# A change to a kernel

A Trainium2 kernel in Tile. Each change is traced through the code before it is run; then its result is given, and at the end why.

## The inputs

From the reference program:

~~~python
D_MODEL = 2048
BATCH = 1
SEQ = 512
DEPTH = 2
N_MIXERS = 2
N_ATTN_LAYERS = (DEPTH + 1) // 2
N_RWKV_LAYERS = DEPTH // 2
N_VRES_LAYERS = max(N_RWKV_LAYERS - 1, 0)
DA_HEAD_DIM = 128
DA_VALUE_DIM = 2 * DA_HEAD_DIM
DA_HEADS = D_MODEL // DA_VALUE_DIM
DA_WIDTH = DA_HEADS * DA_VALUE_DIM
DA_IN_COLS = 4 * DA_WIDTH
ROPE_THETA = 10000.0
Q_BLOCK = 128
RW_HEAD_DIM = 64
RW_HEADS = D_MODEL // RW_HEAD_DIM
RW_WIDTH = RW_HEADS * RW_HEAD_DIM
DECAY_RANK = max(32, int(round(1.8 * D_MODEL ** 0.5 / 32)) * 32)
ICLR_RANK = max(32, int(round(1.8 * D_MODEL ** 0.5 / 32)) * 32)
VRES_RANK = max(32, int(round(1.3 * D_MODEL ** 0.5 / 32)) * 32)
RW_IN_COLS = 4 * RW_WIDTH + DECAY_RANK + ICLR_RANK
RW_SPLITS = [RW_WIDTH, 2 * RW_WIDTH, 3 * RW_WIDTH, 4 * RW_WIDTH, 4 * RW_WIDTH + DECAY_RANK]
GN_EPS = 64e-5
NORM_EPS = 1e-6
kernel_name = "hybrid_diffattn_rwkv7_interleaved"
F32 = jnp.float32
~~~

The reference program's inputs, by name, type and shape:

~~~text
x: float32 [1, 512, 2048]
positions: int32 [1, 512]
norm_w: float32 [2, 2048]
da_w_in: float32 [1, 2048, 8192]
da_q_gain: float32 [1, 128]
da_k_gain: float32 [1, 128]
da_lam_q1: float32 [1, 128]
da_lam_k1: float32 [1, 128]
da_lam_q2: float32 [1, 128]
da_lam_k2: float32 [1, 128]
da_subln_w: float32 [1, 256]
da_w_out: float32 [1, 2048, 2048]
rw_w_in: float32 [1, 2048, 8384]
rw_mu: float32 [1, 8384]
rw_w0: float32 [1, 2048]
rw_decay_up: float32 [1, 96, 2048]
rw_a0: float32 [1, 2048]
rw_iclr_up: float32 [1, 96, 2048]
rw_k_k: float32 [1, 2048]
rw_k_a: float32 [1, 2048]
rw_r_k: float32 [1, 32, 64]
rw_gn_w: float32 [1, 2048]
rw_gn_b: float32 [1, 2048]
rw_w_out: float32 [1, 2048, 2048]
rw_vres_down: float32 [0, 2048, 64]
rw_vres_mu: float32 [0, 64]
rw_v0: float32 [0, 2048]
rw_vres_up: float32 [0, 64, 2048]
~~~

## The kernel

This version passes the check below. Parts that the changes do not touch are left out, as marked.

~~~python
import math
from contextlib import ExitStack
import numpy as np
import concourse.bacc as _bacc
import concourse.bass as bass
import concourse.tile as tile
from concourse import mybir
from concourse._compat import with_exitstack
from concourse.bass_utils import run_bass_kernel_spmd
from concourse.masks import make_identity
F32 = mybir.dt.float32
F32R = mybir.dt.float32r
# ... lines 13 to 19 left out
P = 128
D = 2048
T = 512
KT = D // P
NT = T // P
NH = 8
# ... lines 26 to 30 left out
AHEAD, SCAN, SOLVE = 2000, 5000, 4000
# ... lines 32 to 51 left out
def load_w(g, raw, block, k0, ks, queue=None):
    with g.tc.issue_after(g.last) if g.last and not queue else ExitStack():
        ld = (queue or g.nc.sync).dma_start(out=raw[:, ks, :], in_=block[:, k0 + ks.start : k0 + ks.stop, :])
    g.last = ld.ins if g.last and not queue else g.last
# ... lines 56 to 62 left out
def split_w(g, block, kg, cols, k0, raw=None):
    nc = g.nc
    held = raw is not None and block is not None
    if raw is None:
        raw = g.wraw.tile([P, kg, cols], F32, name="wraw", tag="wraw")
        load_w(g, raw, block, k0, slice(0, kg))
    n = kg // 2
    his, los = [], []
    for k in range(0, kg, n):
        hi = g.wh.tile([P, n, cols], F32R, name="wh", tag="wh")
        lo = g.wl.tile([P, n, cols], F32R, name="wl", tag="wl")
        with ExitStack() as after:
            if held and k0 + k < 4:
                for ins in g.made[k0 + k - 1] if k0 + k else [g.made_prm]:
                    after.enter_context(g.tc.issue_after(ins))
            nc.scalar.copy(hi[:], raw[:, k : k + n])
            g.split = nc.vector.tensor_sub(lo[:], raw[:, k : k + n], hi[:].bitcast(F32)).ins
        his.append(hi)
        los.append(lo)
    return Halves(his, n), Halves(los, n)
# ... lines 83 to 88 left out
class Chain:
    def __init__(self, g, steps, delay=0, at=0, rank=SCAN):
        self.steps, self.wait, self.at, self.rank = steps, delay, at, rank
        g.chains.append(self)
    def step(self, g):
        with g.tc.high_priority(offset=self.rank):
# ... lines 95 to 99 left out
        if self.wait is None:
            g.chains.remove(self)
    def finish(self, g):
        while self.wait is not None:
            with g.tc.issue_after(g.m.ins):
                self.step(g)
class Solve:
# ... lines 107 to 110 left out
    def step(self, g, m=None):
        g.at = m
        with g.tc.high_priority(offset=SOLVE):
            self.wait = next(self.steps, None)
        if self.wait is None:
            g.solve = None
    def finish(self, g):
        while self.wait is not None:
            self.step(g)
# ... lines 120 to 132 left out
def unit_tok(g, aH, aL, block, cols, npp=NT, more=None, late=True):
# ... lines 134 to 136 left out
    KG = 1024 // cols
    m = None
    for k0 in range(0, KT, KG):
        raw, fine = g.first.pop(0) if g.first else (None, False)
# ... lines 141 to 157 left out
    for r0, n, ap in pieces:
# ... lines 159 to 163 left out
    ps = g.ps.tile([P, 512], F32, name="prp", tag="pa", bufs=2)
# ... lines 165 to 198 left out
    for i, nm in enumerate(("da_q_gain", "da_k_gain")):
# ... lines 200 to 258 left out
        with g.tc.high_priority(offset=AHEAD):
# ... lines 260 to 294 left out
def attention(g, h, qkT, qkL, sq, vg, gap, rows=None, yT=None):
    nc, w = g.nc, g.work
    V, VL, G = vg.V, vg.VL, vg.G
    blocks = [Ctx() for _ in range(NT)]
    def scores(t):
        b, N = blocks[t], (t + 1) * P
# ... lines 301 to 304 left out
        for c in range(2):
# ... lines 306 to 314 left out
            nc.scalar.activation(p_[:, :N], s[:, :N], AF.Exp, bias=nb[:, c : c + 1],
                                 scale=sq[:, t, c : c + 1], accum_out=sm[:, c : c + 1])
# ... lines 317 to 323 left out
    def turn(t):
        b, N = blocks[t], (t + 1) * P
# ... lines 326 to 328 left out
        b.at = w.tile([P, 512], F32R, name="at", tag="at", bufs=1)
# ... lines 330 to 378 left out
    g.rowsplit = b.ins
    return hh, hl
class Feed:
    def __init__(self, g, src, n, home, ring=8, first=(6, 4)):
        self.g, self.src, self.n, self.home, self.ring, self.raw, self.rows = g, src, n, home, ring, [], []
        self.load(first[0])
        self.split(first[1])
    def load(self, upto):
        for k in range(len(self.raw), min(upto, self.n)):
            self.raw.append(self.home(k))
            self.g.nc.sync.dma_start(out=self.raw[k], in_=self.src[k * P : (k + 1) * P, :])
# ... lines 390 to 402 left out
        self.pairs, self.i = pairs, i
    def __getitem__(self, k):
        return self.pairs[k][self.i]
KP = 8
GROUPS = ((0, 2), (2, 2), (4, 2), (6, 2))
LOW = {"BKT": 2, "VS": 2, "AR": 3, "BK": 1, "LT": 1, "SX": 3}
QH, VH = 0, 1
class Seven:
# ... lines 411 to 427 left out
        with self.g.tc.high_priority(offset=0):
            self.form_sums(i)
    def form_sums(self, i):
        g, k0 = self.g, GROUPS[i][0]
# ... lines 432 to 450 left out
    def fetch(self, raw, k0, half, h, add=False):
        n = raw.shape[1]
        src = self.win[h, half, :, k0 : k0 + n, :]
# ... lines 454 to 460 left out
        return self.g.tc.high_priority(offset=AHEAD)
    def raw(self, n, k0, half, h):
        with self.ahead:
            raw = self.g.wraw.tile([P, n, 512], F32, name="wraw", tag="wraw")[:]
# ... lines 465 to 484 left out
    def product(self, out, lhs, raw, then=None, first=True, end=True):
        for k, n in GROUPS:
            raws = raw(k, n)
            for i, w in enumerate(self.split(raws)):
                for t in range(2):
                    mm3(self.g.nc, out[t][:], *lhs(k + i, t), w[0][:], w[1][:], first and k + i == 0,
                        end and k + i == KP - 1, self.g, True)
            if then:
                then(k, n, raws)
    def copy(self, out, ps):
        with self.g.tc.high_priority(offset=SCAN):
            for o, x in zip(out, ps):
                self.g.nc.scalar.copy(o[:], x[:])
    def take(self, out, x, y, op=ALU.add):
        with self.g.tc.high_priority(offset=SCAN):
            for o, a, b in zip(out, x, y):
                self.g.nc.vector.tensor_tensor(out=o[:], in0=a[:], in1=b[:], op=op)
    def queries(self, q, last):
# ... lines 503 to 506 left out
        with self.g.tc.high_priority(offset=SCAN):
            norm_qk(self.g, q)
        self.turning = Chain(self.g, keys(self.g, q, qkT, 9), 1, self.g.ticks + (42 if last else 34))
        return qkT
    def first_rows(self):
        g = self.g
        pairs = [g.low.tile([P, 2, T], F32, name="yr", tag=t, bufs=LOW[t]) for t in ("LT", "SX", "SX", "SX")]
        g.feed = Feed(g, g.yd, KT - 2, lambda k: pairs[k // 2][:, k % 2] if k < KP else g.spare(k), 6, (KP, 0))
    def head(self, h):
        g, A, B, U, W, T = self.g, self.A, self.B, self.U, self.W, self.T
        q, q01, q23, held = QK(g, 0), [], [], []
        def tile_of(k, n):
            return [T[:, k : k + n]]
        def grow(k0, half):
            def then(k, n, raws):
                self.fetch(T[:, k : k + n], k0 + k, half, h, True)
            return then
        def renew(k, n, raws):
            if h + 1 < NH:
                self.fetch(T[:, k : k + n], KP + k, QH, h + 1)
        def keep(k, n):
            if k + n < KP:
                held.append(self.raw(n, k, VH, h))
            else:
                q23.extend(q.more(2))
                held.append([x[:, None, :] for x in q23])
                for i, x in enumerate(held[-1]):
                    self.fetch(x, k + i, VH, h)
            return held[-1]
        def widen(k, n, raws):
            for i, x in enumerate(raws):
# ... lines 538 to 540 left out
        P3 = self.rows(KP, 0), lambda k, n: self.raw(n, KP + k, VH, h)
        P4 = self.form("S2"), tile_of, grow(KP, VH)
        P5 = self.rows(KP, 1), tile_of, renew
        P6 = self.form("S1"), lambda k, n: held[k // 2]
        P7 = self.form("S4"), tile_of, grow(0, QH)
        sub = ALU.subtract
        if h == 1:
# ... lines 548 to 550 left out
            self.copy(U, A)
            self.product(A, *P1)
            q01.extend(q.more(2))
            self.copy(q01, B)
            self.take(q01, q01, U, sub)
            self.product(B, *P4)
            self.copy(W, A)
            self.take(W, W, U)
            self.product(A, *P6)
            self.take(q01, q01, B, sub)
            self.take(W, W, B)
            A, B = B, A
        else:
            self.product(B, *P7)
            self.product(A, *P2, end=False)
            q01.extend(q.more(2))
            self.copy(q01, B)
            self.product(B, *P1)
            self.copy(U, A)
            if h == NH - 1:
                self.first_rows()
                P4 = P4[0], P4[1], lambda k, n, raws: [grow(KP, VH)(k, n, raws), g.feed.split(k + n)]
            self.product(A, *P4, first=False)
            self.copy(W, B)
            self.product(B, *P6)
            self.take(q01, q01, A, sub)
            self.take(W, W, A)
        self.product(A, *P5)
        self.take(q01, q01, B)
        self.take(q23, B, W, sub)
# ... lines 581 to 583 left out
        self.take(W, W, A)
        for c in [c for c in g.chains if c is not self.turning]:
            c.finish(g)
        vg = VG(g)
        self.take(U, U, B)
        with g.tc.high_priority(offset=AHEAD if h == NH - 1 else 0):
            for t, x in ((2, W[0]), (3, W[1]), (0, U[0]), (1, U[1])):
                vg.convert(g, t, x)
        self.A, self.B = B, A
        return qkT + (q.sq, vg)
NS = 6
KG = 2
FIRST = {0: 8, 1: 0}
PLAIN = (6, 14)
PLACES = {"11": (0, 0), "12": (0, 1), "21": (1, 0), "22": (1, 1)}
class Forms:
    def __init__(self, g, src, raws, homes):
        self.g, self.src, self.raws, self.homes = g, src, raws, homes
        self.at = {nm: [None] * len(homes) for nm in ("S1", "S2", "S3", "S4")}
# ... lines 603 to 609 stand in the diff
        for i, homes in enumerate(self.homes):
# ... lines 611 to 617 stand in the diff
                pool, t, m = tags[0]
                both = pool.tile([P, 2, n, 256], F32R, name="f" + nm, tag=t, bufs=m)
                at = [both[:, 0], both[:, 1]]
            else:
                at = [x[0].tile([P, n, 256], F32R, name="f" + nm, tag=x[1], bufs=x[2])[:] if type(x) is tuple else x
                      for x in tags]
            out = []
            for x in range(KG // n):
                hi, lo, v = at[2 * x], at[2 * x + 1], o[:, x * n : (x + 1) * n]
                nc.scalar.copy(hi, v)
                nc.vector.tensor_sub(lo, v, hi.bitcast(F32))
                out += [(hi[:, k], lo[:, k]) for k in range(n)]
            self.at[nm][i] = out
def add_w(g, raw, w, k0, c):
    g.nc.gpsimd.dma_start(out=raw, in_=w[c // 512, :, k0 : k0 + KG, :], accum_op=ALU.add)
class Blocks:
    def __init__(self, g, w, load, rows, sums, c0, x, acc, Ts, banks, done):
        self.g, self.w, self.load, self.rows, self.sums, self.banks, self.done = g, w, load, rows, sums, banks, done
        self.c1, self.c2, self.x, self.acc, self.Ts = c0, c0 + 512, x, acc, Ts
    def products(self, out, lhs, wt, first, end):
        for k in range(KG):
            for t in range(2):
                aH, aL = lhs(k, t)
                mm3(self.g.nc, out[t][:], aH, aL, wt[0][:, k, :], wt[1][:, k, :], first and k == 0,
                    end and k == KG - 1, self.g, True)
    def block(self, k0, t0):
        return lambda k, t: [x[:, t0 + t * P : t0 + (t + 1) * P] for x in self.rows[k0 + k]]
    def prod(self, out, i, form, raw, first=False, end=False):
        wt = split_w(self.g, None, KG, 512, 0, raw)
        if form in PLACES:
            t, kb = PLACES[form]
            lhs = self.block(FIRST[kb] + i * KG, t * 256)
        else:
            lhs = lambda k, t: [x[:, t * P : (t + 1) * P] for x in self.sums.at[form][i][k]]
        self.products(out, lhs, wt, first, end)
    def plain(self, k0, c, *outs):
# ... lines 654 to 667 stand in the diff
                self.g.nc.vector.tensor_tensor(out=a, in0=a, in1=b[:], op=op)
    def first11(self, i):
        if not i:
            self.X = self.banks(0)
        load_w(self.g, self.Ts[i], self.w[self.c1 // 512], FIRST[0] + i * KG, slice(0, KG))
        self.prod(self.X, i, "11", self.Ts[i], i == 0, i == NS // KG - 1)
        add_w(self.g, self.Ts[i], self.w, FIRST[0] + i * KG, self.c2)
        if i == NS // KG - 1:
            self.take("11", self.X)
    def first12(self, i, bank):
        if not i:
            self.y = self.banks(bank)
        if i < NS // KG:
# ... lines 681 to 719 stand in the diff
        self.done("22")
        self.take("21", X)
        z = self.banks(2)
        for i in range(N):
            if i == last and begin:
                begin(g.m)
            self.prod(z, i, "22", Ts[i], i == 0, i == last)
        self.take("21", z)
        self.done("21")
def outputs_of(g, one, two, feed, finish, begin=None):
    def pace(n):
# ... lines 731 to 738 stand in the diff
            one.sums.load(0)
    for i in range(N):
        pace(s)
        pace(s + 1)
        one.first11(i)
# ... lines 744 to 749 stand in the diff
    for i in range(N):
        two.first11(i)
    two.rest(begin)
def loader(g, w, homes):
    homes = list(homes)
    def load(k0, c):
        homes.append(homes.pop(0))
        pool, tag, bufs = homes[-1]
        raw = pool.tile([P, KG, 512], F32, name="wraw", tag=tag, bufs=bufs)
        load_w(g, raw, w[c // 512], k0, slice(0, KG))
        return raw
    return load
def flat(t):
    n = "abc"[: len(t.shape) - 1]
    n = " ".join(n)
    return t[:].rearrange(f"p {n} -> p ({n})").rearrange("p (k c) -> p k c", k=KG)
def layer0(g, aps):
    nc, tc = g.nc, g.tc
    lx = ExitStack()
    g.lc = lx.enter_context(tc.tile_pool(name="lc0", bufs=1))
    with ExitStack() as cx:
        tmpc = cx.enter_context(tc.tile_pool(name="tmpc", bufs=1))
# ... lines 772 to 775 left out
        def load_x(xt, cs, at):
            with tc.issue_after(g.last) if g.last else ExitStack():
                g.last = nc.sync.dma_start(
                    out=xt[:, :, at], in_=aps["x"][0, :, cs].rearrange("(t p) c -> p t c", p=P)).ins
        def load_first(k0, ks, queue=None):
            return load_w(g, g.first[k0 // 2][0], aps["da_w_in"][0, 0], k0, ks, queue)
        warm = g.ps.tile([P, 512], F32, name="warm", tag="pa", bufs=2)
        def warm_up(n, m=None):
            for _ in range(n):
                with tc.issue_after(m) if m else ExitStack():
                    m = nc.tensor.matmul(warm[:, :P], g.ident[:], g.ident[:], start=True, stop=True).ins
            return m
        with tc.high_priority(offset=AHEAD):
            xs += [xp.tile([P, NT, 512], F32, name=f"x{cb}") for cb in range(4)]
            g.first += [(g.wraw.tile([P, 2, 512], F32, name="wraw", tag="wraw"), i == 0) for i in range(3)]
# ... lines 791 to 795 left out
            on = g.const.tile([P, 1], F32, name="on")
            nc.vector.memset(on[:], 0.0)
            g.on = on
            with tc.issue_after(first):
                nc.scalar.copy(on[:], on[:])
# ... lines 801 to 809 left out
        g.last = None
        g.hH, g.hL, g.made = [], [], []
        def more(n, m):
            for k in range(len(g.hH), min(n, KT)):
                ps = g.ps.tile([P, 512], F32, name="xT", tag="pa", bufs=2)
                cb, c0 = k // 4, k % 4 * P
                for t in range(NT):
                    with tc.issue_after(m.ins if m else warmed):
                        last = nc.tensor.transpose(ps[:, t * P : (t + 1) * P], xs[cb][:, t, c0 : c0 + P], g.ident[:])
                if k == 0:
                    warm_up(7, last.ins)
                with tc.high_priority(offset=AHEAD):
                    g.made.append(make_h(g, ps, k))
        qk0 = unit_tok(g, g.hH, g.hL, aps["da_w_in"][0, 0], 512, more=more)
        sc = g.tmpc.tile([P, NT, 4], F32, name="ssc")
        for cb in range(4):
            for t in range(NT):
                junk = xp.tile([P, 512], F32, name="junkx", tag="junkx")
                with tc.issue_after(g.made[min(4 * cb + 4 + t, KT - 1)][0]):
                    nc.scalar.activation(junk[:], xs[cb][:, t, :], AF.Square, accum_out=sc[:, t, cb : cb + 1])
        nc.vector.reduce_sum(ss[:], sc[:], AX.X)
        nc.vector.tensor_scalar(ss[:], ss[:], 1.0 / D, EPS, ALU.mult, ALU.add)
# ... lines 832 to 835 left out
        with tc.issue_after(g.made[9][0]), tc.issue_after(g.made[9][1]):
# ... lines 837 to 840 left out
        with tc.issue_after(g.made[9][1]):
# ... lines 842 to 846 left out
    with ExitStack() as cx:
        g.work = cx.enter_context(tc.tile_pool(name="work", bufs=2))
# ... lines 849 to 853 left out
        for c in list(g.chains):
            c.finish(g)
        out = VG(g)
        with tc.high_priority(offset=AHEAD):
            for t in range(NT):
                out.convert(g, t, vg[t])
        before = qkT + (q.sq, out)
# ... lines 861 to 867 left out
        Tt = g.work.tile([P, KP, 512], F32, name="Tt", tag="T", bufs=1)
        g.spare = lambda k: Tt[:, (0, 1, 2, 3, 6, 7)[k % 6]]
        feed, rows = g.feed, g.feed.rows
        ch = Chain(g, attention(g, NH - 1, *before, 20, rows, Tt[:, 4:6]), 8)
        g.ssx = g.const.tile([P, NT, 4], F32, name="ssx")
        g.hH, g.hL, xs = [], [], []
        def new_x(cb):
# ... lines 875 to 877 left out
            elif cb == 2:
                xq = Tokens([w.tile([P, 512], F32, name="xq", tag="t1", bufs=4) for _ in range(NT)])
            else:
                both = [w.tile([P, 2, 512], F32, name="xq", tag=t, bufs=1) for t in ("VL", "V")]
                xq = Tokens([x[:, i] for x in both for i in range(2)])
            xs.append(xq)
        def store_x(cb, t):
            xr = xs[cb][:, t, :]
            junk = g.ps.tile([P, 512], F32, name="junkx", tag="pb")
            with tc.high_priority(offset=SCAN):
                nc.scalar.activation(junk[:], xr, AF.Square, accum_out=g.ssx[:, t, cb : cb + 1])
            nc.scalar.dma_start(out=g.xd[t * P : (t + 1) * P, cb * 512 : cb * 512 + 512], in_=xr)
        one = lambda *tags: [(g.const if t[:2] == "dd" else g.low if t in LOW else g.work, t, LOW.get(t, 1))
                             for t in tags]
        homes = ({"S1": one("dd0H", "dd0L"), "S2": one("BKT"), "S4": one("BKT"), "S3": one("VS")},
                 {"S1": one("VS"), "S2": one("AR"), "S4": one("AR"), "S3": one("G")},
                 {"S1": one("BK"), "S2": one("LT"), "S4": one("dd1H", "dd1L"), "S3": one("p0", "p1")})
        for cb in range(4):
            new_x(cb)
        sx = [g.low.tile([P, KG, 512], F32, name="frow", tag="SX", bufs=LOW["SX"])[:] for _ in range(3)]
        sums = Forms(g, g.yd, ((sx[0], sx[1]), (sx[2], Tt[:, 6:8]), (Tt[:, 0:2], Tt[:, 2:4])), homes)
        def acc_of(c0):
            return lambda nm: [xs[c0 + PLACES[nm][1]][:, 2 * PLACES[nm][0] + i, :] for i in range(2)]
        def done_of(c0):
            def done(nm):
                for i in range(2):
                    store_x(c0 + PLACES[nm][1], 2 * PLACES[nm][0] + i)
            return done
        def banks(i):
            if i < 2:
                return [g.pp.tile([P, 512], F32, name="pp", tag="pp") for _ in range(2)]
            return [g.ps.tile([P, 512], F32, name="z", tag="pa", bufs=2) for _ in range(2)]
        load = loader(g, aps["da_w_out"], ((g.wraw, "wraw", 3),))
        rs = g.work.tile([P, NT], F32, name="rs1", tag="al", bufs=1)
        ss = g.work.tile([P, NT], F32, name="ss1", tag="yT", bufs=1)
        def scale(cb, t):
            nc.vector.tensor_scalar(xs[cb][:, t, :], xs[cb][:, t, :], rs[:, t : t + 1], None, ALU.mult)
        def normalise(half):
            with tc.high_priority(offset=SOLVE):
                nc.vector.reduce_sum(ss[:, half], g.ssx[:, half], AX.X)
                nc.vector.tensor_scalar(ss[:, half], ss[:, half], 1.0 / D, EPS, ALU.mult, ALU.add)
                rsqrt(g, rs[:, half], ss[:, half], 2, "r4")
                if half.start == 0:
                    for t in range(2):
                        scale(0, t)
        def more_h(n, m):
            for k in range(len(g.hH), min(n, KT)):
                xq, c0 = xs[k // 4], k % 4 * P
                ps = g.ps.tile([P, 512], F32, name="xT", tag="pa", bufs=2)
                for t in range(NT):
                    if c0 == 0 and t >= 2:
                        scale(k // 4, t)
                    with tc.issue_after(m.ins) if m else ExitStack():
                        nc.tensor.transpose(ps[:, t * P : (t + 1) * P], xq[:, t, c0 : c0 + P], g.ident[:])
                with tc.high_priority(offset=AHEAD):
                    make_h(g, ps, KT + k)
        def half_h(k, half, m, bank=(g.ps, "pa", 2)):
            ps = bank[0].tile([P, 512], F32, name="xT", tag=bank[1], bufs=bank[2])
            for i in range(2):
                xq, c0 = xs[(k + i) // 4], (k + i) % 4 * P
                for t in range(2):
                    tt, at = 2 * half + t, (2 * i + t) * P
                    if c0 == 0 and half:
                        scale((k + i) // 4, tt)
                    with tc.issue_after(m.ins) if m else ExitStack():
                        nc.tensor.transpose(ps[:, at : at + P], xq[:, tt, c0 : c0 + P], g.ident[:])
            for i in range(2):
                with tc.high_priority(offset=AHEAD):
                    make_h(g, ps[:, 256 * i : 256 * i + 256], KT + k + i, k + i, half)
        def begin(m):
            normalise(slice(0, 2))
            for k in (0, 2):
                half_h(k, 0, m, (g.pp, "pp", 4))
            for cb in range(1, 4):
                for t in range(2):
                    scale(cb, t)
        T2 = g.low.tile([P, KG, 512], F32, name="T2", tag="AR", bufs=LOW["AR"])[:]
        pairs = [Blocks(g, aps["da_w_out"], load, rows, sums, 512 * c, aps["x"][0], acc_of(c),
                        [flat(g.C), flat(g.S), T2], banks, done_of(c)) for c in (0, 2)]
        outputs_of(g, *pairs, feed, lambda m: ch.finish(g), begin)
        normalise(slice(2, 4))
        pts = [g.ps.tile([P, 512], F32, name="lora", tag=tag) for tag in ("pb", "pc")]
        lora = aps["rw_lora"]
        def products(k, wt, s, m):
            for c in range(2):
                wh, wl = [x[:, k % 4, c * RK : (c + 1) * RK] for x in wt]
                m = mm3(nc, pts[c][:RK, s], wh, wl, g.hH[k][:, s], g.hL[k][:, s],
                        k == 0 and s.start == 0, k == KT - 1, g, True)
            return m
        m, wts = g.m, []
        turns = [(k, half) for half in range(2) for k in range(0, KT // 2, 2)]
        for i, (k, half) in enumerate(turns):
            if 0 < i < len(turns) - 1:
# ... lines 971 to 973 left out
            if half == 0 and k % 4 == 0:
                wts.append(split_w(g, lora, 4, 2 * RK, k))
            for kk in (k, k + 1):
                m = products(kk, wts[kk // 4], slice(256 * half, 256 * half + 256), m)
        for k in range(KT // 2, KT):
            if k % 4 == 0:
                wts.append(split_w(g, lora, 4, 2 * RK, k))
# ... lines 981 to 983 left out
        for i in range(2):
# ... lines 985 to 987 left out
            g.dwda.append(split_act(g, m[:RK, :], g.const, f"dd{i}"))
    lx.close()
def make_h(g, ps, col, k=None, half=None):
    nc = g.nc
    if not half:
        g.hH.append(g.hp.tile([P, T], F32R, name="hH", tag="hH"))
        g.hL.append(g.hp.tile([P, T], F32R, name="hL", tag="hL"))
    s = slice(0, T) if half is None else slice(256 * half, 256 * half + 256)
    hh, hl = [x[-1 if k is None else k][:, s] for x in (g.hH, g.hL)]
    w = g.prm_a[:, col : col + 1]
    m = nc.scalar.activation(hh, ps[:], AF.Copy, scale=w)
    d = nc.vector.scalar_tensor_tensor(hl, ps[:], w, hh.bitcast(F32), ALU.mult, ALU.subtract)
    return m.ins, d.ins
def split_act(g, src, pool, tag):
    nc = g.nc
    hh = pool.tile(list(src.shape), F32R, name="sH" + tag, tag=tag + "H", bufs=1)
    hl = pool.tile(list(src.shape), F32R, name="sL" + tag, tag=tag + "L", bufs=1)
    nc.scalar.copy(hh[:], src)
    nc.vector.tensor_sub(hl[:], src, hh[:].bitcast(F32))
    return hh, hl
def unit_chan(g, block, cols, step=P, more=None, behind=(), pts=None):
    nc = g.nc
    n = cols // step
    pts = pts or [g.pp.tile([P, 512], F32, name="pp", tag="pp") for _ in range(n)]
    KG = 8 if cols == P else 4
    m = None
    for k0 in range(0, KT, KG):
        wh, wl = split_w(g, block, KG, cols, k0)
# ... lines 1016 to 1027 left out
def shift_mix(g, ps, rows, mu, omu, tag, bufs=2):
    nc, w = g.nc, g.work
    o_ = w.tile([P, T], F32, name="mix" + tag, tag=tag, bufs=bufs) if tag else g.ys.pop(0)
    nc.scalar.activation(o_[:rows, :], ps[:rows, :], AF.Copy, scale=omu)
    nc.vector.scalar_tensor_tensor(o_[:rows, 1:], ps[:rows, 0 : T - 1], mu, o_[:rows, 1:], ALU.mult, ALU.add)
    return o_
C = 64
NC_ = T // C
HALF = 32
# ... lines 1037 to 1040 left out
def rwkv_consts(g, aps):
# ... lines 1042 to 1045 left out
    pbs = [(16 * i, 16, r16(r)) for i, r in enumerate(rows)]
# ... lines 1047 to 1055 left out
    ps = g.ps.tile([P, 512], F32, name="pt", tag="pa", bufs=2)
# ... lines 1057 to 1061 left out
    nc.vector.tensor_scalar(g.omu[:], g.mu[:], -1.0, 1.0, ALU.mult, ALU.add)
    nc.vector.tensor_scalar(g.omut[:], g.mut[:], -1.0, 1.0, ALU.mult, ALU.add)
    g.prm = {}
    for nm, i, a, b in (("hw0", 0, 0.5, 0.0), ("ha0", 1, 0.5, 0.0), ("kk", 2, 1.0, 0.0), ("nkk", 2, -1.0, 0.0),
# ... lines 1066 to 1068 left out
        nc.vector.tensor_scalar(o[:], pb[:, 16 * i : 16 * i + 16], a, b, ALU.mult, ALU.add)
        g.prm[nm] = o
        yield 1
    for nm, first, second in (("bk_s0", "hkk", "hka"), ("bk_b0", "hkk", "omka"),
                              ("bk_s1", "hka", "hkk"), ("bk_b1", "omka", "hkk")):
# ... lines 1074 to 1078 left out
def rwkv_masks(g):
# ... lines 1080 to 1083 left out
    g.TT = [c.tile([P, NC_, 2, C], F32, name=f"TT{i}") for i in range(2)]
    for TT in g.TT:
# ... lines 1086 to 1103 left out
class Pair:
    done, now, scale = False, False, None
# ... lines 1106 to 1112 left out
def soon(g, pieces=None):
# ... lines 1114 to 1116 left out
def stage1(g, j, k, up):
# ... lines 1118 to 1120 left out
    ch = lambda ap: ap.rearrange("p (c t) -> p c t", c=NC_)
    th = []
    for i, nm in enumerate(("hw0", "ha0")):
        (uH, uL), (xH, xL) = up, g.dwda[i]
        ps = g.ps.tile([P, 512], F32, name="pt", tag="pb", bufs=2)
# ... lines 1126 to 1136 left out
    p.BK = g.low.tile([P, NC_, 2, C], F32, name="BK", tag="BK", bufs=1)
# ... lines 1138 to 1155 left out
    def scales():
        for i in range(2):
            nc.scalar.activation(p.BK[:, :, i, :], ch(tha[:]), AF.Identity, bias=col(f"bk_b{i}"),
                                 scale=col(f"bk_s{i}"))
# ... lines 1160 to 1178 left out
def gram(g, j, p):
    nc, w, BK = g.nc, g.work, p.BK
# ... lines 1181 to 1190 left out
    with g.tc.high_priority(offset=AHEAD):
# ... lines 1192 to 1209 left out
    ps = g.ps.tile([P, 512], F32, name="pt", tag="pb", bufs=2)
# ... lines 1211 to 1234 left out
    ps = g.ps.tile([P, 512], F32, name="pt", tag="pb", bufs=2)
# ... lines 1236 to 1243 left out
def t_solve(g, j, p):
# ... lines 1245 to 1247 left out
    LT = g.low.tile([P, HALF, HALF], F32, name="LT", tag="LT", bufs=1)
# ... lines 1249 to 1283 left out
def t_first(g, j, p):
    nc, w = g.nc, g.work
    p.solve.finish(g)
    p.X = w.tile([P, NC_, HALF], F32, name="X", tag="X", bufs=1)
    p.px = px = g.ps.tile([P, 512], F32, name="px", tag="pd", bufs=1)
    N = NC_ * HALF
# ... lines 1290 to 1293 left out
    for _, _, _, hi in BLOCKS:
        nc.scalar.copy(p.X[hi], px[hi, :N].rearrange("p (c s) -> p c s", c=NC_))
    for h, b0, _, _ in BLOCKS:
        r_ = slice(b0, b0 + C)
        nc.scalar.copy(p.G[r_, :, 0, h, :], p.AR[r_, :, 0, :])
def t_second(g, j, p):
    nc, TT, px = g.nc, g.TT[j % 2], p.px
    N = NC_ * HALF
# ... lines 1302 to 1305 left out
    for h, b0, lo, _ in BLOCKS:
# ... lines 1307 to 1311 left out
    ps = g.ps.tile([P, 512], F32, name="pt", tag="pd", bufs=1)
# ... lines 1313 to 1320 left out
    p.VS = g.low.tile([P, NC_, 2, C], F32, name="VS", tag="VS", bufs=2)
    ps = g.ps.tile([P, 512], F32, name="pt", tag="pd", bufs=1)
# ... lines 1323 to 1335 left out
def gated(g, j, p, gt, last=False):
# ... lines 1337 to 1352 left out
def scan_pair(g, j, p, gap, gap_s, others):
    nc, w, VS = g.nc, g.work, p.VS
    both = lambda ap: ap.rearrange("p h n -> p (h n)")
# ... lines 1356 to 1395 left out
    with g.tc.high_priority(offset=AHEAD):
# ... lines 1397 to 1402 left out
        for h, _ in HEADS:
# ... lines 1404 to 1418 left out
def normal(g, p):
# ... lines 1420 to 1424 left out
    nc.vector.reduce_sum(var[:], sq[:], AX.X)
    nc.vector.tensor_scalar(var[:], var[:], 1.0 / C, GN_EPS, ALU.mult, ALU.add)
    rs = g.small.tile([P, NG], F32, name="rsg", tag="rsg")
    rsqrt(g, rs[:], var[:], NG, "r8")
    def scale():
        nc.vector.tensor_mul(yc[:], yc[:], rs[:, :, None].to_broadcast([P, NG, C]))
    p.scale = scale
    if p.now:
        p.scale()
def finish_y(g, j, p):
    p.done = True
    nc, yc = g.nc, p.yc
    ps = g.ps.tile([P, 512], F32, name="pt", tag="pd", bufs=1)
# ... lines 1438 to 1440 left out
    nc.vector.scalar_tensor_tensor(p.y[:], ps[:], g.prm["hgw"][:, j : j + 1], p.y[:], ALU.mult, ALU.add)
def layer1(g, aps):
    nc, tc = g.nc, g.tc
    with ExitStack() as cx:
        g.lc = cx.enter_context(tc.tile_pool(name="lc1", bufs=1))
        g.work = cx.enter_context(tc.tile_pool(name="work1", bufs=2))
        rwkv_masks(g)
        w = g.work
        g.ys = [w.tile([P, T], F32, name="y", tag="y", bufs=4) for _ in range(4)]
        pairs = []
        def proj(i, j, **k):
            return unit_chan(g, aps["rw_w_in"][i, j], P, **k)[0]
        def begin(j, turns=()):
            c0 = j * P
            u = g.wraw.tile([RK, 2, P], F32, name="upw", tag="wraw")
# ... lines 1456 to 1458 left out
            pairs.append(stage1(g, j, shift_mix(g, proj(1, j, behind=turns), P, *mus(g, 1, j), "k", 1),
                                up))
        def receptances(j):
            def piece(f, i, p):
                def follow(m):
                    with tc.high_priority(offset=SCAN), tc.issue_after(m.ins):
                        f(g, i, p)
                return follow
            behind = [(39 if j == 1 else 39, lambda m: norms(g, j, pairs[j], m))]
            if j:
                behind += [(27 if j > 1 else 45, lambda m: [mask_gram(g, pairs[j - 1], h, m) for h in range(2)]),
                           (18 if j == 1 else 12, piece(t_first, j - 1, pairs[j - 1])),
                           (39 if j == 1 else 33, piece(t_second, j - 1, pairs[j - 1]))]
            return shift_mix(g, proj(0, j, behind=behind), P, *mus(g, 0, j), "r", 1)
        begin(0)
        r = receptances(0)
        for j in range(D // P):
            p = pairs[j]
            if j:
                others = [(1, lambda p=p: turn_keys(g, p, 0)), (2, lambda p=p: turn_keys(g, p, 4)),
                          (4, lambda p=p: turn_values(g, p))]
                if j > 1:
                    others.append((5 if j + 1 < D // P else 3, lambda i=j - 2: finish_y(g, i, pairs[i])))
                gaps = (6, 7) if j == 1 else (7, 8) if j < D // P - 1 else (5, 6)
                chain(g, j - 1, pairs[j - 1], 3 if j > 1 else 22, *gaps, others)
            ar = stage2(g, j, r, p)
            for q in pairs[j - 2 : j - 1] if j > 1 else ():
                q.now = True
                if q.scale:
                    with tc.issue_after(ar.ins):
                        q.scale()
            p.now = j + 2 >= D // P
            def behind(m, j=j, p=p):
                if j > 1:
                    pairs[j - 2].chain.finish(g)
                with tc.issue_after(m.ins):
# ... lines 1495 to 1497 left out
            if j + 1 == D // P:
                hooks.append((39, lambda m, p=p: [mask_gram(g, p, h, m) for h in range(2)]))
# ... lines 1500 to 1504 left out
            if j + 1 < D // P:
                begin(j + 1, turns)
            def finished(m, i=j - LAG):
                with tc.issue_after(m.ins):
                    gated(g, i, pairs[i], held)
                g.ys.extend((held, pairs[i].y))
            if j:
                gps = proj(3, j - 1, behind=[(36, finished)] if j >= LAG else ())
                held = gate(g, j - 1, gps, None)
# ... lines 1514 to 1516 left out
        gts = [held, gate(g, j, proj(3, j), "E")]
        feed = Feed(g, g.yd2, KT - 2, lambda k: w.tile([P, T], F32, name="yr", bufs=1, tag=(
            "r", "k", "th0", "th1", "l", "f", "xH", "xL")[k % 8])[:])
        rows = feed.rows
        def all_rows(n, m):
            feed(n, m)
            q = pairs[j - 1]
            if n >= 10 and not q.done:
                q.chain.finish(g)
                with tc.issue_after(m.ins):
                    finish_y(g, j - 1, q)
                    gated(g, j - 1, q, gts[0], True)
        def last_rows(m):
            rows.append(split_row(g, gts[0][:]))
            p.chain.finish(g)
            finish_y(g, j, p)
            gated(g, j, p, gts[1], True)
            rows.append(split_row(g, gts[1][:]))
        one = lambda *tags: [(g.low if t in LOW else w, t, {"y": 4}.get(t, LOW.get(t, 1))) for t in tags]
        homes = ({"S1": one("BKT"), "S2": one("BKT"), "S4": one("l", "f"), "S3": one("y", "y")},
                 {"S1": one("VS"), "S2": one("VS"), "S4": one("xH", "xL"), "S3": one("y", "y")},
                 {"S1": one("th0", "th1"), "S2": one("r", "k"), "S4": one("E", "thg"), "S3": one("yc", "v")})
        frow = [[g.low.tile([P, KG, 512], F32, name="frow", tag=t, bufs=1)[:] for t in ("LT", "BK")]]
        for _ in range(2):
            both = w.tile([P, 2, KG, 512], F32, name="frow", tag="G1", bufs=2)
            frow.append([both[:, i] for i in range(2)])
        sums = Forms(g, g.yd2, frow, homes)
        def sides(c0, early):
            acc = {}
            def acc_of(nm):
                if nm not in acc:
                    t = early if nm == "11" else "AR"
                    acc[nm] = g.low.tile([P, 2, 512], F32, name="acc", tag=t, bufs=3)
                return [acc[nm][:, i, :] for i in range(2)]
            def done(nm):
                t, c = PLACES[nm]
                for i, a in enumerate(acc_of(nm)):
                    r0, c1 = (2 * t + i) * P, c0 + 512 * c
                    nc.scalar.dma_start(out=aps["out"][r0 : r0 + P, c1 : c1 + 512], in_=a)
            return acc_of, done
        def banks(i):
# ... lines 1558 to 1564 stand in the diff
            acc_of, done = sides(c0, "SX")
            two.append(Blocks(g, aps["rw_w_out"], load, rows, sums, c0, g.xd, acc_of, Ts, banks, done))
        outputs_of(g, *two, all_rows, last_rows)
@with_exitstack
def body(ctx, tc, nc, aps):
    g = Ctx()
    g.nc, g.tc = nc, tc
    g.last, g.first, g.ticks = None, [], 0
    g.chains, g.later, g.soon, g.late, g.state, g.solve = [], [], [], [], None, None
    g.hp = ctx.enter_context(tc.tile_pool(name="hp", bufs=16))
    g.wh = ctx.enter_context(tc.tile_pool(name="whp", bufs=4))
    g.wl = ctx.enter_context(tc.tile_pool(name="wlp", bufs=4))
    g.low = ctx.enter_context(tc.tile_pool(name="low", bufs=1))
    g.const = ctx.enter_context(tc.tile_pool(name="const", bufs=1))
    g.wraw = ctx.enter_context(tc.tile_pool(name="wrawp", bufs=3))
    g.small = ctx.enter_context(tc.tile_pool(name="small", bufs=3))
    dr = ctx.enter_context(tc.tile_pool(name="dr", bufs=1, space=DRAM))
    g.yd = dr.tile([D, T], F32, name="yd")
    g.yd2 = dr.tile([D, T], F32, name="yd2")
# ... lines 1584 to 1587 left out
    for n, layer in ((4, layer0), (2, layer1)):
        with tc.tile_pool(name="pp", bufs=n, space=PSUM) as g.pp, \
                tc.tile_pool(name="ps", bufs=1, space=PSUM) as g.ps:
            layer(g, aps)
_INS = ["x", "positions", "norm_w", "da_w_in", "da_q_gain", "da_k_gain", "da_lam_q1", "da_lam_k1", "da_lam_q2",
        "da_lam_k2", "da_subln_w", "da_w_out", "rw_w_in", "rw_mu", "rw_w0", "rw_decay_up", "rw_a0", "rw_iclr_up",
        "rw_k_k", "rw_k_a", "rw_r_k", "rw_gn_w", "rw_gn_b", "rw_w_out"]
ORDERS = {1: (1, 0, 2), 2: (2, 1, 0, 3), 3: (2, 3, 1, 0, 4), 4: (4, 2, 1, 0, 3, 5)}
def kernel(**inputs):
    nc = _bacc.Bacc("TRN2", target_bir_lowering=False, num_devices=1, dynamic_dma_scratch_size=1024)
    arrays, aps = {}, {}
# ... lines 1599 to 1604 left out
    for n in ("da_w_out", "rw_w_out"):
# ... lines 1606 to 1610 left out
        aps[n] = nc.dram_tensor(f"in_{n}_dram", a.shape, mybir.dt.from_np(a.dtype), kind="ExternalInput").ap()
# ... lines 1612 to 1616 left out
~~~

## The check

Each version is built for the chip and then run in the instruction-level simulator with its race detector on. The run must end, and the outputs must be finite and agree with the reference within bounds. A version can fail by a data race, a semaphore race, a deadlock, NaN or inf, wrong values, a read of memory that it has not written, or a refusal by the build. The simulator fills memory that was never written with NaN and refuses most reads of bytes that still belong to an earlier tile. Tile gives a tile its slot at its first write; tiles of one tag take their slots in the order in which the code first writes them, while other ready work may be reordered; a deadlock over slots is found when the kernel is built.

## Change 1, to the kernel above

~~~diff
--- before.py
+++ after.py
@@ -603,7 +603,7 @@
     def load(self, i):
         for r, kb in zip(self.raws[i], (0, 1)):
             k0 = FIRST[kb] + i * KG
-            self.g.nc.gpsimd.dma_start(
+            self.g.nc.sync.dma_start(
                 out=r, in_=self.src[k0 * P : (k0 + KG) * P, :].rearrange("(k p) t -> p k t", p=P))
     def make(self, nm):
         nc = self.g.nc
@@ -611,7 +611,8 @@
             (a, b), (c, d) = [(r[:, :, 0:256], r[:, :, 256:512]) for r in self.raws[i]]
             o, x, y, op = {"S1": (d, b, d, ALU.subtract), "S2": (d, d, a, ALU.subtract),
                            "S4": (c, c, d, ALU.add), "S3": (b, a, b, ALU.subtract)}[nm]
-            nc.vector.tensor_tensor(out=o, in0=x, in1=y, op=op)
+            with self.g.tc.issue_after(self.g.rowsplit):
+                nc.vector.tensor_tensor(out=o, in0=x, in1=y, op=op)
             tags = homes[nm]
             n = KG if len(tags) < 2 * KG else 1
             if len(tags) == 1:
@@ -654,14 +655,12 @@
         wt = split_w(self.g, None, KG, 512, 0, self.load(k0, c))
         for out, t0, first, end in outs:
             self.products(out, self.block(k0, t0), wt, first, end)
-    def copy(self, nm, ps, sign=1.0):
-        nc, (t, c) = self.g.nc, PLACES[nm]
-        with self.g.tc.high_priority(offset=SCAN):
-            for i in range(2):
-                nc.scalar.activation(self.acc(nm)[i], ps[i][:], AF.Copy, scale=sign)
+    def want(self, *names):
+        for nm in names:
+            t, c = PLACES[nm]
+            for i, a in enumerate(self.acc(nm)):
                 r0 = (2 * t + i) * P
-                nc.gpsimd.dma_start(out=self.acc(nm)[i], accum_op=ALU.add,
-                                    in_=self.x[r0 : r0 + P, self.c1 + c * 512 : self.c2 + c * 512])
+                self.g.nc.sync.dma_start(out=a, in_=self.x[r0 : r0 + P, self.c1 + c * 512 : self.c2 + c * 512])
     def take(self, nm, ps, op=ALU.add):
         with self.g.tc.high_priority(offset=SCAN):
             for a, b in zip(self.acc(nm), ps):
@@ -681,39 +680,41 @@
             self.prod(self.y, i, "12", self.load(FIRST[1] + i * KG, self.c1), i == 0)
         else:
             self.plain(PLAIN[0], self.c1, (self.y, 0, False, True))
-            self.copy("11", self.y)
+            self.take("11", self.y)
     def rest(self, begin=None, then=lambda nm: None):
         g, w, c1, c2, Ts, X = self.g, self.w, self.c1, self.c2, self.Ts, self.X
         N = NS // KG
         last = N - 1
         y, z = self.banks(1), self.banks(2)
         self.plain(PLAIN[0], c1, (z, 256, True, False))
+        self.want("21", "22")
         self.plain(PLAIN[1], c1, (y, 0, True, True), (z, 256, False, True))
         self.take("11", y)
         self.done("11")
-        self.copy("21", z)
+        self.take("21", z)
         then("S2")
         y, z = self.banks(1), self.banks(2)
         for i in range(N):
             self.prod(y, i, "S1", Ts[i], i == 0, i == last)
             add_w(g, Ts[i], w, FIRST[1] + i * KG, c2)
-        self.copy("22", y)
+        self.take("22", y)
         then("S4")
-        for n, k0 in enumerate(PLAIN):
-            self.plain(k0, c2, (z, 256, n == 0, n == 1), (y, 0, False, False))
-        self.take("22", z)
+        self.plain(PLAIN[0], c2, (z, 256, True, False), (y, 0, False, False))
+        self.want("12")
         for i in range(N):
             self.prod(X, i, "S2", Ts[i], end=i == last)
             add_w(g, Ts[i], w, FIRST[1] + i * KG, c1)
-        self.copy("12", X, -1.0)
+        self.take("12", X, ALU.subtract)
         then("S3")
         b22 = []
         for i in range(N):
             b22.append(self.load(FIRST[1] + i * KG, c2)[:])
-            self.prod(y, i, "S4", b22[i], end=i == last)
+            self.prod(y, i, "S4", b22[i])
             add_w(g, b22[i], w, FIRST[0] + i * KG, c2)
+        self.plain(PLAIN[1], c2, (z, 256, False, True), (y, 0, False, True))
         self.take("12", y)
         self.done("12")
+        self.take("22", z)
         for i in range(N):
             self.prod(X, i, "S3", b22[i], end=i == last)
         self.take("22", X, ALU.subtract)
@@ -731,8 +732,10 @@
         feed(4 + n // 2, g.m)
     N, s = NS // KG, 0
     for i in range(N + 1):
-        for x, (b, bank) in enumerate(((two, 0), (one, 1))):
+        for b, bank in ((one, 1), (two, 0)):
             pace(s)
+            if i == N - 1 and b is two:
+                b.want("11")
             b.first12(i, bank)
             s += KG
         if i == 1:
@@ -744,6 +747,7 @@
         s += KG
         if i:
             one.sums.load(i)
+    one.want("11")
     finish(g.m)
     one.sums.make("S1")
     one.rest(then=one.sums.make)
@@ -1558,7 +1562,7 @@
             if i == 0:
                 return [g.pp.tile([P, 512], F32, name="pp", tag="pp") for _ in range(2)]
             return [g.ps.tile([P, 512], F32, name="pt", tag=("pb", "pc")[i - 1], bufs=2) for _ in range(2)]
-        Ts = [flat(x) for x in g.TT] + [g.low.tile([P, KG, 512], F32, name="T2", tag="SX", bufs=3)[:]]
+        Ts = [flat(g.TT[0]), g.low.tile([P, KG, 512], F32, name="T2", tag="SX", bufs=3)[:], flat(g.TT[1])]
         load = loader(g, aps["rw_w_out"], ((g.wraw, "wraw", 3),))
         two = []
         for c0 in (0, 1024):
~~~

### Trace

1. Hunks in the diff's order.
 - `Forms.load`: the row loads from `yd`/`yd2` into `self.raws[i]` move from the gpsimd queue to the sync queue.
 - `Forms.make`: the VectorE `tensor_tensor` gains an `issue_after(self.g.rowsplit)` edge.
 - `Blocks.copy` is removed. `want(*names)` replaces it: a plain sync DMA of `x` into each `acc(nm)` half, [128, 512] fp32.
 - `first12`: `copy("11", self.y)` becomes `take("11", self.y)`.
 - `rest`: three `copy` calls become `take`, `want("21", "22")` and `want("12")` appear, and the `PLAIN[1]` product with `c2` moves after the S4 loop.
 - `outputs_of`: the order within the first loop becomes one, two. `b.want("11")` is added for `two` at i == N-1, and `one.want("11")` is added after the `first11` loop.
 - Layer 1 `Ts`: the SX tile becomes index 1, and `flat(g.TT[1])` becomes index 2.

2. `Forms.load` on sync. The operation is a plain fp32 copy from DRAM to SBUF, with no cast and no accumulate. The Trainium skill's DMA page ties only accumulate and cast to GpSimd, so either queue is legal. The access pattern is unchanged: partition first, then k of 2, then 512 columns. The loads read `yd` rows that other DMAs wrote, and Tile tracks that dependency and places the semaphores itself. The queue change alters issue time only.

3. `issue_after(g.rowsplit)`. Who sets the name? `attention` ends with `g.rowsplit = b.ins`. The whole attention chain for head 7 is drained by `finish(g.m)`, that is `ch.finish(g)`, before `one.sums.make("S1")`, so the name exists in layer 0. In layer 1 it may still be the layer 0 instruction, which is older and already issued; whether an unprinted line resets it cannot be read. An edge to an instruction already issued holds nothing back.

4. What did the removed `copy` do? It wrote the accumulator first: `nc.scalar.activation(self.acc(nm)[i], ps[i][:], AF.Copy, scale=sign)`. Then a gpsimd accumulate DMA added `x`. It was therefore the initial write of every `acc(nm)`. Its replacement, `take`, is `tensor_tensor(out=a, in0=a, in1=b[:], op=op)`, which reads `a`. Each first `take` now requires an earlier `want` of the same name by the same `Blocks`.

5. Names in `rest`. `want("21", "22")` stands before `take("21", z)`, and before `take("22", y)` after the S1 loop. `want("12")` stands before `take("12", X, ALU.subtract)`, and x − X equals the old −X + x. These three names are initialised in time for both `one` and `two`.

6. Name "11" for `two`. NS = 6 and KG = 2, so N = 3 and the loop runs i = 0..3.
 - i = 0: `two.first12(0, 0)` makes `y` and multiplies.
 - i = 2 == N-1: `b.want("11")` runs with b = two, then `first12(2)`.
 - i = 3: `first12` falls to the else branch: `plain(PLAIN[0], …)`, then `take("11", self.y)`.
 The write by DMA precedes the reading `take`, and Tile orders the two. Later, `two.first11(2)` takes "11" again, and `rest` takes it a third time. This side closes.

7. Name "11" for `one`. Is there a `want` before its first `take`?
 - i = 0, 1, 2: `one.first12` performs only `prod`. The condition `i == N - 1 and b is two` is false for `one`.
 - i = 3: `one.first12(3, 1)` enters the else branch and runs `self.take("11", self.y)`. No `one.want("11")` has run yet.
 - The next loop, i = 0, 1, 2: `one.first11(2)` reaches `i == NS // KG - 1` and runs `self.take("11", self.X)`.
 - Only then does `one.want("11")` run.
 So two `take`s precede the only `want` of that name.

8. Could those bytes hold something valid? In layer 0, `acc_of(0)("11")` gives `xs[0][:, 0, :]` and `xs[0][:, 1, :]`, made by `new_x(0)`. The body for cb 0 is left out. The printed users of `xs[0]` are `store_x`, `scale` and the transposes, all after `done`. In the kernel above, `copy` overwrote these halves without reading them. No printed line fills them before the `take`.
 Layer 1 shows the same without a gap: `acc[nm] = g.low.tile([P, 2, 512], F32, name="acc", tag=t, bufs=3)` is a fresh SX tile, and the first instruction on it is this `tensor_tensor`, which reads `in0=a`.

9. Could scheduling move the `want` ahead of the `take`s? Both `take`s precede it in program order and write the same tile, so the later DMA is a write after write and after read. Tile keeps that order. Even with harmless contents the DMA would then overwrite both partial sums, leaving x plus only the `rest` contribution: wrong values in block 11 of `one`. The unwritten read comes earlier.

10. The moved `PLAIN[1]` product. `z` opens with `PLAIN[0]` as `(z, 256, True, False)` and ends with `(z, 256, False, True)`. `y` continues through S4 with `end` false, then ends in the same `plain`. The bank pairs stay open and neither is reopened between, and `take("22", z)` follows. The sums are unchanged.

11. The layer 1 `Ts` order. `first11(i)` writes `Ts[i]` by `load_w` before `prod` reads it, whichever tile it is. The SX slots carry T2 and two "11" accumulators, three in all against `bufs=3`. No excess arises.

12. Weighing. The fault in step 7 lies on every schedule: `one.first12(3, 1)` runs a VectorE add whose `in0` is an accumulator that nothing in that tile has written. It is met first in layer 0, where the slot is unwritten or still carries an earlier tile's bytes, and the simulator refuses or flags such a read. NaN in the output, or lost partial sums after the late `want("11")`, would come behind it. The forecast is a failure by a read of memory not written.

Verdict before the run: it reads memory that it has not written, or goes out of bounds (chance of passing: 4 in 100).

### Result

The version deadlocked.

~~~text
DeadlockException: Deadlock detected!
Tile wraw_9206 (needed by I-9207, InstDMACopy from kernel.py::54) is waiting for a slot of tag 'wraw' (without tag= or offset=, a tile's tag is its name) of pool 'wrawp' (bufs=3); all of that tag's slots are held by wraw_9137, wraw_9160, wraw_9183.
Tile VS_10830 (needed by I-11148, InstMemset from kernel.py::1362) is waiting for a slot of tag 'VS' (without tag= or offset=, a tile's tag is its name) of pool 'low' (bufs=2); all of that tag's slots are held by fS1_8848, fS3_9125.
If the tiles on a line above must be live at the same time, raise bufs= for their tag or give some of them another tag.
  line 1617, in kernel: with tile.TileContext(nc) as tc:
~~~

## Trying a fix

The message says `wraw_9206` finds all three `wrawp` slots held by `wraw_9137`, `wraw_9160` and `wraw_9183`. In `rest`, the S4 loop loads three `b22` tiles, N being 3, and the S3 loop still reads them. The change put `self.plain(PLAIN[1], c2, ...)` between those loops, so its `load` asks for a fourth tile. `split_w` writes `wh` and `wl` in code order, so the S3 splits cannot pass it and free `b22`. `VS_10830`, behind it, waits on `fS1_8848` and `fS3_9125`, forms of this unfinished work. The product must load before `b22` does; just before that loop it still follows S2, and S4 then closes `y`. Separately, step 7's late `one.want("11")` is a real fault that the build stopped short of; it must precede `one.first12(3, 1)`.

~~~diff
--- before.py
+++ after.py
@@ -707,10 +707,10 @@
         self.take("12", X, ALU.subtract)
         then("S3")
+        self.plain(PLAIN[1], c2, (z, 256, False, True), (y, 0, False, False))
         b22 = []
         for i in range(N):
             b22.append(self.load(FIRST[1] + i * KG, c2)[:])
-            self.prod(y, i, "S4", b22[i])
+            self.prod(y, i, "S4", b22[i], end=i == last)
             add_w(g, b22[i], w, FIRST[0] + i * KG, c2)
-        self.plain(PLAIN[1], c2, (z, 256, False, True), (y, 0, False, True))
         self.take("12", y)
         self.done("12")
@@ -735,5 +735,5 @@
         for b, bank in ((one, 1), (two, 0)):
             pace(s)
-            if i == N - 1 and b is two:
+            if i == (N - 1 if b is two else N):
                 b.want("11")
             b.first12(i, bank)
@@ -748,5 +748,4 @@
         if i:
             one.sums.load(i)
-    one.want("11")
     finish(g.m)
     one.sums.make("S1")
~~~

The `PLAIN[1]` tile can be released before the third `b22` tile needs its slot, so three slots suffice. Each side now fills "11" once before its first `take`; the SX order stays `two`, `one`, T2. The remaining risk is layer 1, which the build never finished placing: earlier AR and SX writes could meet left-out holders, and the row loads on the sync queue are untried there. The accounted slots fit, so passing is more likely than not. Chance of passing: 77 in 100.

The patched version deadlocked.

~~~text
DeadlockException: Deadlock detected!
Tile ysq_22201 (needed by I-22202, InstActivation from kernel.py::1426) is waiting for a slot of tag 'LT' of pool 'low' (bufs=1); all of that tag's slots are held by frow_21734.
Tile acc_22911 (needed by I-22912, InstDMACopy from kernel.py::663) is waiting for a slot of tag 'AR' of pool 'low' (bufs=3); all of that tag's slots are held by acc_22314, acc_22317, acc_22491.
Tile wraw_22631 (needed by I-22632, InstDMACopy from kernel.py::54) is waiting for a slot of tag 'wraw' (without tag= or offset=, a tile's tag is its name) of pool 'wrawp' (bufs=3); all of that tag's slots are held by wraw_22457, wraw_22574, wraw_22608.
[cut]
~~~

### A second try, on top of the first

The first fault, `wraw` held across the S4 and S3 loops, is gone: the build now gets into layer 1, where a fault that it hid shows. `ysq_22201`, of `normal`, needs the one LT slot, held by `frow_21734`, the row tile of `sums.load(0)`. That tile is free once `make` has read it for S1, S2 and S3; for i = 0 each form has its own home, so VectorE could run them ahead of the products. The change's `issue_after(self.g.rowsplit)` forbids this if, as is likely, a left-out line of `split_row` resets `rowsplit`: `last_rows` splits the last row just before `make("S1")`, and that row needs `ysq`. The cycle is `ysq`, last row, forms, `frow`. The `acc_22911` and `wraw_22631` lines follow from the stalled products; the rest is cut. The edge must stay out of layer 1; layer 0, already placed, keeps it.

~~~diff
--- before.py
+++ after.py
@@ -612,5 +612,5 @@
             o, x, y, op = {"S1": (d, b, d, ALU.subtract), "S2": (d, d, a, ALU.subtract),
                            "S4": (c, c, d, ALU.add), "S3": (b, a, b, ALU.subtract)}[nm]
-            with self.g.tc.issue_after(self.g.rowsplit):
+            with self.g.tc.issue_after(self.g.rowsplit) if self.src is self.g.yd else ExitStack():
                 nc.vector.tensor_tensor(out=o, in0=x, in1=y, op=op)
             tags = homes[nm]
~~~

Without the edge in layer 1, the four forms of i = 0 depend on loaded rows and on their homes alone, as in the passing kernel, so `frow` can free LT for `ysq`. Layer 0 is unchanged. The AR count is three per side, and the tiles of `one` free as its blocks are stored. The risks are that `rowsplit` is not what binds, and that the cut part of the message hides another cycle; the match of the waits makes both less likely. Chance of passing: 80 in 100.

The patched version passed the check.

The run confirms that with the last hunk the build ends and the check passes; the patched version was not run on a chip. The last patch takes away only layer 1's edge, so that edge was part of the cycle, and `rowsplit` then named an instruction of layer 1. Which line sets it there is a guess: `g.rowsplit = b.ins` and `return hh, hl` may themselves be the end of `split_row`, so "a left-out line of `split_row`" need not be right. The patch cures the cycles and gives up the late `PLAIN[1]` product and layer 1's form edge. "The product must load before `b22` does" is too strong: a home outside `wraw` would also do. "The edge must stay out of layer 1" is too: layer 1's `sums.load(0)` after `finish` would also leave LT to `ysq`. The "11" hunks were not tested alone.

## Why change 1 failed

The check's description gives the deciding rule: tiles of one tag are first written in code order, so a block cannot be overtaken by the pass that would free its slot if both first write tiles of one tag, as here of `wh` and `wl`. Before the change, both `c2` `PLAIN` blocks ran before any `b22` load.

The second fault needs one rule more: an ordering edge must not make the reader that frees a slot wait for work that needs that slot. Before the change, `make` had no such edge.

On a chip. The build stops while the instructions are being ordered, so no program exists and nothing reaches a chip.

The trace in hindsight. Step 10 fell short: what it says of the sums holds, but it counted only the PSUM banks and assumed that the weight load could get a slot. The three held tiles and the loader's only home, `((g.wraw, "wraw", 3),)`, were printed. Step 12 then ranked an execution fault first, though a slot deadlock is found at build.

Step 3 says that `attention` ends with `g.rowsplit = b.ins`, which the printed code does not support: lines 330 to 378 are left out before it, and `return hh, hl` fits `split_row`, whose result is appended to `rows`, better than `attention`, whose steps `Chain` takes. It rightly left open whether `rowsplit` is reset in layer 1, but then followed only the harmless branch. Following the other, with `sums.load(0)` holding the one LT slot across `finish`, would have raised the second deadlock as a risk.

Steps 7 to 9 name a further fault that the printed code supports. No run reached it: both deadlocks stopped the build, and the patched version already had its cure, `one`'s `want("11")` just before `one.first12(3, 1)`.

To carry over. When a block that loads a tile is moved between the loads of tiles kept for a later pass and that pass, count the live tiles of the tag against `bufs` at that point, and check whether the pass that frees a slot must wait, through tile order of another tag, for the moved block. When an ordering edge is added to a reader that frees a slot, check in each layer that uses it whether the edge's source, or any work that the source waits for, needs that slot.
